# A change to a kernel

A Trainium2 kernel in Tile for eight cores. Each change is traced through the code before it is run; then its result is given, and at the end why.

## The inputs

From the reference program:

~~~python
D_MODEL = 1024
BATCH = 1
SEQ = 512
DEPTH = 1
CONV_A_WIDTH = 512
CONV_A_K = 3
DN_HEADS = 8
DN_DK = 128
DN_DV = 128
DN_CONV_K = 5
CHUNK = 64
DN_QK = DN_HEADS * DN_DK
DN_VW = DN_HEADS * DN_DV
N_BRANCH = 2
D_FF = 2816
N_MOD = 9
EPS = 1e-6
SPLIT_SIZES = (
    CONV_A_WIDTH,
    CONV_A_WIDTH,
    CONV_A_WIDTH,
    2 * DN_QK + DN_VW,
    DN_VW,
    4 * DN_HEADS,
    N_BRANCH * D_MODEL,
)
IN_COLS = sum(SPLIT_SIZES)
SPLIT_OFFSETS = tuple(int(v) for v in np.cumsum(SPLIT_SIZES)[:-1])
kernel_name = "bidir_hybrid_conv_gdn_macaron_adaln"
_drawn_inputs = setup_float32
def setup_float32(seed: int = 0) -> dict:
    key = jax.random.key(0)
    ks = jax.random.split(key, 24)
    L = DEPTH
    f32 = jnp.float32
    def nrm(k, shape, fan_in):
        return jax.random.normal(k, shape, f32) * (fan_in ** -0.5)
    def gain(k, shape):
        return 1.0 + 0.02 * jax.random.normal(k, shape, f32)
    def a_log(k):
        return jnp.log(jax.random.uniform(k, (L, DN_HEADS), f32, minval=1.0, maxval=16.0))
    def dt_bias(k):
        dt = jnp.exp(jax.random.uniform(k, (L, DN_HEADS), f32,
                                        minval=math.log(1e-3), maxval=math.log(1e-1)))
        return dt + jnp.log(-jnp.expm1(-dt))
    return {
        "x": jax.random.normal(ks[0], (BATCH, SEQ, D_MODEL), f32),
        "c": jax.random.normal(ks[1], (BATCH, D_MODEL), f32),
        "w_ada": nrm(ks[2], (L, D_MODEL, N_MOD * D_MODEL), D_MODEL),
        "b_ada": 0.02 * jax.random.normal(ks[3], (L, N_MOD * D_MODEL), f32),
        "norm_ffn1": gain(ks[4], (L, D_MODEL)),
        "w_ffn1_up": nrm(ks[5], (L, D_MODEL, 2 * D_FF), D_MODEL),
        "w_ffn1_down": nrm(ks[6], (L, D_FF, D_MODEL), D_FF),
        "norm_mix": gain(ks[7], (L, D_MODEL)),
        "w_in": nrm(ks[8], (L, D_MODEL, IN_COLS), D_MODEL),
        "conv_a": nrm(ks[9], (L, CONV_A_K, CONV_A_WIDTH), CONV_A_K),
        "conv_dn": nrm(ks[10], (L, DN_CONV_K, 2 * DN_QK + DN_VW), DN_CONV_K),
        "a_log_fwd": a_log(ks[11]),
        "dt_bias_fwd": dt_bias(ks[12]),
        "a_log_bwd": a_log(ks[13]),
        "dt_bias_bwd": dt_bias(ks[14]),
        "dn_norm": gain(ks[15], (L, DN_DV)),
        "w_a_out": nrm(ks[16], (L, CONV_A_WIDTH, D_MODEL), CONV_A_WIDTH),
        "w_b_out": nrm(ks[17], (L, DN_VW, D_MODEL), DN_VW),
        "w_out": nrm(ks[18], (L, D_MODEL, D_MODEL), D_MODEL),
        "norm_ffn2": gain(ks[19], (L, D_MODEL)),
        "w_ffn2_up": nrm(ks[20], (L, D_MODEL, 2 * D_FF), D_MODEL),
        "w_ffn2_down": nrm(ks[21], (L, D_FF, D_MODEL), D_FF),
        "norm_final": gain(ks[22], (D_MODEL,)),
    }
def setup_float32(seed=0):
    import zlib
    import numpy as np
    out = dict(_drawn_inputs(seed))
    spreads = {}
    factors = {'norm_ffn1': 5.49,
     'norm_mix': 2.816,
     'a_log_bwd': 2.843,
     'dn_norm': 45.808,
     'norm_ffn2': 22.89,
     'norm_final': 7.839}
    for name, (base, spread) in spreads.items():
        noise = np.random.default_rng([zlib.crc32(name.encode()), seed]).standard_normal(out[name].shape)
        drawn = base * np.exp(spread * noise) if base else spread * noise
        out[name] = __import__('jax').numpy.asarray(drawn.astype(out[name].dtype))
    for name, factor in factors.items():
        out[name] = (out[name] * factor).astype(out[name].dtype)
    return out
def setup_inputs():
    return {k: jnp.asarray(v).astype(jnp.bfloat16) for k, v in setup_float32(0).items()}
~~~

## The kernel

This version passes the check below. Parts that the changes do not touch are left out, as marked.

~~~python
import numpy as np
import ml_dtypes
import concourse.bass as bass
from concourse import mybir
BF = mybir.dt.bfloat16
F32 = mybir.dt.float32
AF = mybir.ActivationFunctionType
OP = mybir.AluOpType
GROUPS = [list(range(8))]
EPS = 1e-6
T = [34, 30]
N = [272, 240]
OFF = [0, 272]
TOFF = [0, 34]
HID = [(0, 128), (128, 128), (256, 96)]
def input_shard_spec():
    ax = ("core_a", "core_b", "hbm")
    return {k: (None, ax) for k in ("a_log_fwd", "a_log_bwd", "dt_bias_fwd", "dt_bias_bwd")}
def bcast(ap, axis, n):
    a = ap.unsqueeze(axis)
    shape = list(a.shape)
    shape[axis] = n
    return a.broadcast_to(shape)
def level_masks():
    r = np.arange(128)[:, None]
    c = np.arange(128)[None, :]
    m = np.zeros((128, 7, 2, 128), np.float32)
    for l in range(7):
        s = 1 << l
        same = (r // (2 * s)) == (c // (2 * s))
        up = same & ((r // s) % 2 == 0) & ((c // s) % 2 == 1)
        m[:, l, 0, :] = -up.astype(np.float32)
        m[:, l, 1, :] = -up.T.astype(np.float32)
    return m.reshape(128, 7 * 256).astype(ml_dtypes.bfloat16)
def kernel(tc, ins, outs):
    nc = tc.nc
    ET = mybir.EngineType
    with tc.manual_schedule(engines={ET.PE, ET.Activation, ET.DVE, ET.SP}):
        build(tc, ins, outs)
def build(tc, ins, outs):
    nc = tc.nc
    out = outs[0]
    V, S, G, PE = nc.vector, nc.scalar, nc.gpsimd, nc.tensor
# ... lines 44 to 58 left out
    with tc.sbuf_pool(name="sb", bufs=1) as sb, tc.sbuf_pool(name="wk", bufs=2) as wk, tc.psum_pool(name="pp", bufs=1) as pp:
        def psum(name, tag="ps"):
            return pp.tile([128, 512], F32, name=name, tag=tag, bufs=6 if tag == "ps" else 2)
        def psum16(name, tag="ps"):
            return pp.tile([128, 1024], BF, name=name, tag=tag, bufs=6 if tag == "ps" else 2)
        def st(shape, dt, name, tag=None):
            return sb.tile(shape, dt, name=name) if tag is None else sb.tile(shape, dt, name=name, tag=tag)
        def tmp(name, w=272, p=128):
            return wk.tile([p, w], F32, name=name, tag="f32a", bufs=8)
        def kp(ap):
            return ap.rearrange("(k p) c -> p k c", p=128)
        def ld(out_, in_):
            nc.sync.dma_start(out=out_, in_=in_)
        silu_set = lambda: S.preload_act_table_set("silu_and_others")
        ln_set = lambda: S.preload_act_table_set("natural_log_exp_and_others")
        def gather(src, dst, stream, pat):
            with tc.collective(replica_groups=GROUPS, shared_outs=[dst], sems=1, stream=stream) as cc:
                inc = cc.remote_dma_broadcast_einops(dst, src, remote_sem=cc.sems[0], repeat=pat)
                cc.wait_inc(cc.sems[0], inc, acquire=[dst])
        def a2a(src, dst, stream):
            with tc.collective(replica_groups=GROUPS, shared_outs=[dst], sems=1, stream=stream) as cc:
                inc = cc.remote_dma_broadcast_einops(dst, src, remote_sem=cc.sems[0], rearrange="R p S f -> S p R f")
                cc.wait_inc(cc.sems[0], inc, acquire=[dst])
        silu_set()
        cT = st([128, 8], BF, "cT")
        S.dma_start(out=cT[:], in_=ins["c"][0].rearrange("(p k) -> p k", p=128))
# ... lines 85 to 98 left out
        def load_nw(i, ap):
            ld(nw[:, i, :], ap.rearrange("(b p) -> p b", p=128))
# ... lines 101 to 103 left out
        def up_piece(t, src, k0, k1):
            v = kp(src)
            for j in range(2):
                ld(t[:, k0:k1, j, :], v[:, k0:k1, bass.ds(pid * 352 + 2816 * j, 352)])
        def load_dn(t, src):
            ld(t[:, 0:2, :], src[bass.ds(pid * 352, 256), :].rearrange("(m p) c -> p m c", p=128))
            ld(t[:96, 2, :], src[bass.ds(pid * 352 + 256, 96), :])
        def const_tile(val, name):
            t = st([128, 128], BF, name)
            G.memset(t[:], val)
            return t
# ... lines 115 to 118 left out
        ones_v = const_tile(1.0 / 128, "ones_v")
        ones_q = const_tile(1.0, "ones_q")
        ones_e = const_tile(128 * EPS, "ones_e")
        cact = st([128, 8], BF, "cact")
        S.activation(cact[:], cT[:], AF.Silu)
        ln_set()
        def matvec(w, nblk, bias, name):
            ps = psum("ps_" + name)
            for j in range(nblk):
                for k in range(8):
                    PE.matmul(ps[:, j:j + 1], lhsT=w[:, k, j * 128:(j + 1) * 128], rhs=cact[:, k:k + 1], start=(k == 0), stop=(k == 7))
            loc = st([128, nblk], F32, name + "_l")
            V.tensor_tensor(loc[:], ps[:, :nblk], bias[:], OP.add)
            full = st([128, 8, nblk], F32, name)
            gather(loc[:], full[:], name, "R p f -> S p R f")
            return full[:].rearrange("p r j -> p (r j)")
        ss = st([128, 4], F32, "ss")
        rs = st([128, 4], F32, "rs")
        u1 = [st([128, 8, N[h]], BF, f"u1_{h}", f"u13{h}") for h in range(2)]
        xn = st([128, 4, 1024], BF, "xn", "R4")
        pxa = [psum16(f"pxa{t}") for t in range(3)]
        pxb = [psum16(f"pxb{t}", "acc") for t in range(2)]
        wps = psum("wps")
        def warm(n):
            for _ in range(n):
                PE.matmul(wps[:], lhsT=ones_q[:], rhs=bcast(ones_q[:], 1, 4), start=True, stop=True)
        def xdst(b, h):
            if h == 0:
                return pxa[b // 3][:, (b % 3) * 272:(b % 3) * 272 + 272]
            return pxb[b // 4][:, (b % 4) * 240:(b % 4) * 240 + 240]
        def x_ss(t):
            if t % 2 == 0:
                S.activation(xn[:, t, :], xt[:, t, :], AF.Square, accum_out=ss[:, t:t + 1])
            else:
                V.scalar_tensor_tensor(xn[:, t, :], xt[:, t, :], 1.0, xt[:, t, :], OP.mult, OP.mult, accum_out=ss[:, t:t + 1])
        def x_rs(t):
            S.activation(rs[:, t:t + 1], ss[:, t:t + 1], AF.Ln, bias=epst[:, 0:1], scale=1.0 / 1024)
            S.activation(rs[:, t:t + 1], rs[:, t:t + 1], AF.Exp, scale=-0.5)
        def x_tr(t):
            V.tensor_scalar(xn[:, t, :], xt[:, t, :], rs[:, t:t + 1], None, OP.mult)
            for b in range(8):
                xb = xn[:, t, b * 128:(b + 1) * 128]
                if t < 2:
                    PE.transpose(xdst(b, 0)[:, t * 128:(t + 1) * 128], xb, ident[:])
                elif t == 2:
                    PE.transpose(xdst(b, 0)[:, 256:272], xb, ident[:, 0:16])
                else:
                    PE.transpose(xdst(b, 1)[:, 112:240], xb, ident[:])
        def x_tr2b():
            for b in range(8):
                PE.transpose(xdst(b, 1)[:, 0:112], xn[:, 2, b * 128:(b + 1) * 128], ident[:, 16:128])
# ... lines 170 to 173 left out
        ada2 = st([128, 8, 384], BF, "ada2")
        ld(ada2[:], wada[:, :, bass.ds(pid * 384 + 2048, 384)])
        bad2 = st([128, 3], BF, "bad2")
# ... lines 177 to 191 left out
        load_nw(1, ins["norm_mix"][0])
        warm(8)
        x_ss(0)
        x_rs(0)
        x_ss(1)
        x_tr(0)
        x_rs(1)
        x_ss(2)
        x_tr(1)
        x_rs(2)
        x_ss(3)
        x_tr(2)
        A1 = st([128, 8], F32, "A1")
        V.scalar_tensor_tensor(A1[:], m1[:, 8:16], 1.0, nw[:, 0, :], OP.add, OP.mult)
        sh1 = m1[:, 0:8]
        def u1_evac(h):
            for b in range(8):
                src = xdst(b, h)
                dst = u1[h][:, b, :]
                if b in (1, 4, 6):
                    S.activation(dst, src, AF.Identity, bias=sh1[:, b:b + 1], scale=A1[:, b:b + 1])
                else:
                    V.tensor_scalar(dst, src, A1[:, b:b + 1], sh1[:, b:b + 1], OP.mult, OP.add)
        u1_evac(0)
        x_rs(3)
        class Ffn:
            def __init__(f, name, rhs, wup, wd):
                f.name, f.rhs, f.wup, f.wd = name, rhs, wup, wd
                f.hT = [st([128, 3, N[h]], BF, f"{name}_hT{h}", f"hT{h}") for h in range(2)]
                f.bank = {}
            def mm(f, h, m, j, k):
                n = N[h]
                o, w = HID[m]
                p = f.bank[h, m, j]
                r = f.rhs(h, k)
                o_ = p[:w, :n] if len(r.shape) == 2 else p[:w, :n].rearrange("p (r t) -> p r t", r=8)
                PE.matmul(o_, lhsT=f.wup[:, k, j, o:o + w], rhs=r, start=(k == 0), stop=(k == 7))
            def alloc(f, h, m, tag="ps"):
                for j in range(2):
                    f.bank[h, m, j] = psum(f"{f.name}u{j}", tag)
            def act(f, h, m):
                n, w = N[h], HID[m][1]
                s1 = tmp("fs1")
                S.activation(s1[:w, :n], f.bank[h, m, 0][:w, :n], AF.Silu)
                V.tensor_tensor(f.hT[h][:w, m, :], s1[:w, :n], f.bank[h, m, 1][:w, :n], OP.mult)
            def up(f, h, m, tag="ps"):
                f.alloc(h, m, tag)
                for j in range(2):
                    for k in range(8):
                        f.mm(h, m, j, k)
                f.act(h, m)
            def up_k(f, h, hook, hook0):
                for m in range(3):
                    f.alloc(h, m)
                for k0 in (0, 4):
                    if k0 == 4:
                        hook0()
                    for m in range(3):
                        for j in range(2):
                            for k in range(k0, k0 + 4):
                                f.mm(h, m, j, k)
                        if k0 == 4 and m == 1:
                            hook()
                            f.act(h, 0)
                            f.act(h, 1)
                f.act(h, 2)
            def down_init(f, h):
                f.part = st([128, 8, 8 * T[h]], BF, f"{f.name}_part{h}", f"u13{h}")
                return f.part
            def down(f, h, b, gain):
                n, t = N[h], T[h]
                p = psum(f"{f.name}d")
                for m, (o, w) in enumerate(HID):
                    PE.matmul(p[:, :n], lhsT=f.wd[:w, m, b * 128:(b + 1) * 128], rhs=f.hT[h][:w, m, :], start=(m == 0), stop=(m == 2))
                src = p[:, :n].rearrange("p (s t) -> p s t", s=8)
                dst = f.part[:].rearrange("p s (b t) -> p s b t", b=8)[:, :, b, :]
                if b % 2 == 0:
                    V.tensor_scalar(dst, src, gain[:, b:b + 1], None, OP.mult)
                else:
                    S.activation(dst, src, AF.Identity, scale=gain[:, b:b + 1])
            def send(f, h):
                rc = st([128, 8, 8 * T[h]], BF, f"{f.name}_rc{h}", f"rc{h}")
                a2a(f.part[:], rc[:], f"{f.name}{h}")
                return rc
        def reduce8(h, rc, res, name):
            t, o = T[h], TOFF[h]
            p = psum(name)
            pv = p[:, :8 * t].rearrange("p (b t) -> p b t", b=8)
            for i, r in enumerate(res):
                PE.matmul(pv, lhsT=ident[:], rhs=r[:, :, o:o + t], start=(i == 0), stop=False)
            for r in range(8):
                PE.matmul(p[:, :8 * t], lhsT=ident[:], rhs=rc[:, r, :], start=False, stop=(r == 7))
            return pv
        class Norm:
            def __init__(f, src, n, A, sh, dst, sfx):
                f.n, f.sh, f.dst, f.sfx = n, sh, dst, sfx
                f.sq = wk.tile([128, 8, n], BF, name="nsq" + sfx, tag="nsq")
                S.activation(f.sq[:], src, AF.Square)
                f.ha = wk.tile([128, 8, n], F32, name="nha" + sfx, tag="f32a", bufs=8)
                V.tensor_tensor(f.ha[:], src, bcast(A, 2, n), OP.mult)
            def ones(f):
                f.p = psum("nps")
                for b in range(8):
                    PE.matmul(f.p[:, :f.n], lhsT=ones_d[:], rhs=f.sq[:, b, :], start=(b == 0), stop=(b == 7))
            def fin(f):
                n = f.n
                r = wk.tile([128, n], F32, name="nr" + f.sfx, tag="nr")
                S.activation(r[:], f.p[:, :n], AF.Ln, bias=epst[:, 0:1])
                S.activation(r[:], r[:], AF.Exp, scale=-0.5)
                if f.sh is None:
                    V.tensor_tensor(f.dst, f.ha[:], bcast(r[:], 1, 8), OP.mult)
                else:
                    t1 = wk.tile([128, 8, n], F32, name="nt" + f.sfx, tag="f32a", bufs=8)
                    V.tensor_tensor(t1[:], f.ha[:], bcast(r[:], 1, 8), OP.mult)
                    V.tensor_tensor(f.dst, t1[:], bcast(f.sh, 2, n), OP.add)
        def ffn_run(f, gain, res, red_hook, norm_args, after_norm, mid=lambda: None, sent1=lambda: None):
            rc = [None, None]
            f.down_init(0)
            f.up(1, 0, "acc")
            for b in range(8):
                f.down(0, b, gain)
            rc[0] = f.send(0)
            mid()
            f.up(1, 1)
            f.up(1, 2)
            ln_set()
            pv = reduce8(0, rc[0], res, f.name + "r0")
            nm = Norm(pv, T[0], *norm_args(0))
            f.down_init(1)
            f.down(1, 0, gain)
            f.down(1, 1, gain)
            nm.ones()
            red_hook(0, pv)
            nm.fin()
            after_norm(0)
            for b in range(2, 8):
                f.down(1, b, gain)
            rc[1] = f.send(1)
            sent1()
            pv = reduce8(1, rc[1], res, f.name + "r1")
            nm = Norm(pv, T[1], *norm_args(1))
            nm.ones()
            red_hook(1, pv)
            nm.fin()
            after_norm(1)
        win = ins["w_in"][0]
        winv = kp(win)
# ... lines 339 to 343 left out
        def ld_wdn(j):
            ld(wdn[:, j, :, :], winv[:, :, bass.ds(pid * 128 + 1536 + 1024 * j, 128)])
        f1 = Ffn("f1", lambda h, k: u1[h][:, k, :], up1, dn1)
        m2l = []
        def xb_tail():
            x_tr2b()
            x_tr(3)
            u1_evac(1)
            silu_set()
        f1.up_k(0, lambda: m2l.append(matvec(ada2, 3, bad2, "m2")), xb_tail)
        m2 = m2l[0]
        pxo = psum16("pxo", "acc")
        for b in range(8):
            PE.transpose(pxo[:, b * 64:(b + 1) * 64], xo[:, b * 128:(b + 1) * 128], ident[:64, :64])
        xoT = st([128, 8, 64], BF, "xoT")
        V.tensor_copy(xoT[:].rearrange("p b t -> p (b t)"), pxo[:, :512])
        g1 = st([128, 8], F32, "g1")
        V.tensor_scalar(g1[:], m2[:, 0:8], 0.5, None, OP.mult)
        sh2 = m2[:, 8:16]
        A2 = st([128, 8], F32, "A2")
        V.scalar_tensor_tensor(A2[:], m2[:, 16:24], 1.0, nw[:, 1, :], OP.add, OP.mult)
        V.memset(wcb[0:1, 0, 0:1], 0.0)
        ld(wcb[:, :, 64:96], winv[:, :, 5632:5664])
# ... lines 367 to 374 left out
        hres = st([128, 8, 64], F32, "hres")
        uo2 = [st([128, 8, T[h]], BF, f"u2o{h}") for h in range(2)]
        msk_n = st([128, 16, 128], BF, "msk")
        bad3 = st([128, 4], BF, "bad3")
        ada3 = st([128, 8, 512], BF, "ada3", "ada1")
        late = {}
        def f1_hook(h, pv):
            V.tensor_copy(hres[:, :, TOFF[h]:TOFF[h] + T[h]], pv)
            if h == 0:
                S.activation(nega[:], sc4[:, 0:2], AF.Exp)
                V.tensor_scalar(nega[:], nega[:], -1.0, None, OP.mult)
        def f1_sent():
            V.memset(msk_n[0:1, 0, 0:1], 0.0)
            ld(msk_n[:].rearrange("p a c -> p (a c)"), c_msk[:, :])
            for j in range(2):
                ld(wvc[:, :, j, :], winv[:, :, bass.ds(pid * 64 + 512 * (2 - j), 64)])
            step_a()
        def f1_after(h):
            gather(uo2[h][:], u2[h][:], f"u2{h}", "R p b t -> S p R b t")
            if h == 1:
                V.memset(ada3[0:1, 0, 0:1], 0.0)
                ld(ada3[:], wada[:, :, bass.ds(pid * 512 + 5120, 512)])
                ld(bad3[:], bada[bass.ds(pid * 512 + 5120, 512)].rearrange("(j p) -> p j", p=128))
                load_nw(2, ins["norm_ffn2"][0])
                load_nw(3, ins["norm_final"])
                wao = late["wao"] = st([128, 4, 1024], BF, "wao", "R4")
                ld(wao[:], kp(ins["w_a_out"][0]))
                wbo = late["wbo"] = st([128, 8, 1024], BF, "wbo", "R1")
                for k in range(0, 8, 4):
                    ld(wbo[:, k:k + 4, :], kp(ins["w_b_out"][0])[:, k:k + 4, :])
                wo = late["wo"] = st([128, 8, 1024], BF, "wo", "R2")
                for k in range(0, 8, 4):
                    ld(wo[:, k:k + 4, :], kp(ins["w_out"][0])[:, k:k + 4, :])
# ... lines 408 to 424 left out
        hdn = st([128, 1], F32, "hdn")
        def mix_consts():
            V.memset(wdn[0:1, 2, 0, 0:1], 0.0)
            ld_wdn(2)
# ... lines 429 to 436 left out
            for i in range(3):
                for j in range(2):
                    V.tensor_scalar(dga[:, i, j * 64:j * 64 + 64], ident[:64, :64], tapaf[:, i:i + 1], None, OP.mult)
            V.tensor_copy(dt2[:], sc4[:, 2:4])
            V.tensor_copy(hdn[:], dnn[:])
# ... lines 442 to 449 left out
        cbs = st([128, 512], BF, "cbs")
        msk = msk_n[:, 0:14, :]
        negm = msk_n[:, 14:16, :]
        SEG = [(0, 270), (270, 512)]
        fq = []
        def fill(n=1):
            while n > 0 and fq:
                if next(fq[0], "end") == "end":
                    fq.pop(0)
                else:
                    n -= 1
        def drain():
            while fq:
                fill(1)
        def proj(h, w, m, name, box):
            n = N[h]
            p = psum(name)
            box.append(p)
            for k in range(8):
                PE.matmul(p[:m, :n].rearrange("p (r t) -> p r t", r=8), lhsT=w(k), rhs=u2[h][:, :, k, :], start=(k == 0), stop=(k == 7))
                if k == 3:
                    yield
        def p_cbba(h):
            n, o = N[h], OFF[h]
            box = []
            yield from proj(h, lambda k: wcb[:, k, :], 96, "pcb", box)
            p = box[0]
            S.activation(baT[64:96, o:o + n], p[64:96, :n], AF.Copy)
            S.activation(cbs[0:64, o:o + n], p[0:64, :n], AF.Copy)
        def p_qkv(h, j):
            n, o = N[h], OFF[h]
            box = []
            yield from proj(h, lambda k: wdn[:, j, k, :], 128, "pqkv", box)
            p = box[0]
            if j == 0:
                S.activation(pre[j][:, 2 + o:2 + o + n], p[:, :n], AF.Copy)
            else:
                V.tensor_copy(pre[j][:, 2 + o:2 + o + n], p[:, :n])
            yield
        def conv_mm(h, j):
            s0, s1 = SEG[h]
            n = s1 - s0
            p = psum("cv")
            for i in range(5):
                PE.matmul(p[:, :n], lhsT=dg[:, j, i, :], rhs=pre[j][:, s0 + i:s1 + i], start=(i == 0), stop=(i == 4))
            return p
        def c_q(h):
            s0, s1 = SEG[h]
            p = conv_mm(h, 0)
            S.activation(yqT[:, s0:s1], p[:, :s1 - s0], AF.Silu)
            G.tensor_tensor(sqqT[:, s0:s1], yqT[:, s0:s1], yqT[:, s0:s1], OP.mult)
            yield
        def c_v(h):
            s0, s1 = SEG[h]
            p = conv_mm(h, 2)
            S.activation(yvT[:, s0:s1], p[:, :s1 - s0], AF.Silu)
            yield
        def p_z(h):
            n, o = N[h], OFF[h]
            box = []
            yield from proj(h, lambda k: wdn[:, 3, k, :], 128, "pz", box)
            zt = tmp("zt")
            S.activation(zt[:, :n], box[0][:, :n], AF.Silu)
            G.tensor_scalar(zw[:, o:o + n], zt[:, :n], hdn[:], None, OP.mult)
            yield
        def p_g(h, j):
            n, t, to = N[h], T[h], TOFF[h]
            box = []
            yield from proj(h, lambda k: wg[:, j, k, :], 128, "pg", box)
            gt = tmp("gt")
            S.activation(gt[:, :n], box[0][:, :n], AF.Tanh, scale=0.5)
            G.tensor_scalar(gpay[:, :, j, to:to + t], gt[:, :n].rearrange("p (s t) -> p s t", s=8), 0.5, 0.5, OP.mult, OP.add)
            yield
        def p_vc(h):
            n, o = N[h], OFF[h]
            box = []
            yield from proj(h, lambda k: wvc[:, k, :, :].rearrange("p j c -> p (j c)"), 128, "pvc", box)
            p = box[0]
            cvs = tmp("cvs", p=64)
            S.activation(cvs[:, :n], p[64:128, :n], AF.Copy)
            V.tensor_tensor(cpre[:, 1 + o:1 + o + n], cvs[:, :n], p[:64, :n], OP.mult)
            S.activation(cbs[64:128, o:o + n], cbs[0:64, o:o + n], AF.Copy)
            yield
        def conv_a():
            p = psum("cva")
            for i in range(3):
                PE.matmul(p[:, :512], lhsT=dga[:, i, :], rhs=cpre[:, i:i + 512], start=(i == 0), stop=(i == 2))
            for h in range(2):
                n, o, t, to = N[h], OFF[h], T[h], TOFF[h]
                V.tensor_tensor(gpay[:, :, 2, to:to + t], p[:, o:o + n].rearrange("p (s t) -> p s t", s=8),
                                cbs[:, o:o + n].rearrange("p (s t) -> p s t", s=8), OP.mult)
        def u4(ap):
            return ap.rearrange("p (u i) -> p u i", u=4)
        class Grp:
            def __init__(f, g):
                f.g = g
                f.cs = [2 * g, 2 * g + 1]
            def tile(f, shape, dt, name):
                return st(shape, dt, f"{name}{f.g}")
            def ks(f, t, c):
                o = f.cs[c] * 128
                return t[:, o:o + 128]
            def dec_a(f):
# ... lines 553 to 557 left out
                f.xs = wk.tile([128, 4, 2], F32, name="xs")
                V.tensor_scalar(f.xs[:, 0:2, :], pv[:, 0:2, :], -1.0, None, OP.mult)
                V.tensor_tensor(f.xs[:, 2:4, :], pv[:, 2:4, :], bcast(dt2[:], 2, 2), OP.add)
                f.ax = wk.tile([128, 4, 2], F32, name="ax")
# ... lines 562 to 564 left out
                sp = wk.tile([128, 4, 2], F32, name="sp")
                V.scalar_tensor_tensor(sp[:], f.xs[:], 0.0, f.ax[:], OP.max, OP.add)
                f.gg = f.tile([128, 2, 2], F32, "gg")
                V.tensor_tensor(f.gg[:], sp[:, 2:4, :], bcast(nega[:], 2, 2), OP.mult)
                f.beta = f.tile([128, 2, 2], F32, "beta")
                S.activation(f.beta[:], sp[:, 0:2, :], AF.Exp, scale=-1.0)
            def dec_b(f):
                f.pgc = psum("pgc")
                for d in range(2):
                    PE.matmul(f.pgc[:, d * 2:d * 2 + 2], lhsT=tri_t[:, d, :], rhs=f.gg[:, d, :], start=True, stop=True)
                f.pgb = psum("pgb")
                for u in range(4):
                    PE.matmul(f.pgb[:, u * 128:(u + 1) * 128], lhsT=f.gg[:, u // 2, u % 2:u % 2 + 1].broadcast_to([128, 128]), rhs=tri_t[:, u // 2, :], start=(u == 0), stop=False, skip_group_check=True)
            def dec_c(f):
                f.gc = f.tile([128, 4], F32, "gc")
                V.tensor_copy(f.gc[:], f.pgc[:, :4])
                f.e1 = wk.tile([128, 4, 128], F32, name="e1", bufs=1)
            def e1_ts(f, u):
                V.tensor_scalar(f.e1[:, u, :], f.pgb[:, u * 128:(u + 1) * 128], f.gc[:, u:u + 1], 0.0, OP.subtract, OP.max)
            def dec_d(f):
                S.activation(f.e1[:], f.e1[:], AF.Exp, scale=-1.0)
                f.egc = wk.tile([128, 4], F32, name="egc")
                S.activation(f.egc[:], f.gc[:], AF.Exp)
            def front(f):
                h = f.g
                s0, s1 = SEG[h]
                m = s1 - s0
                yield from p_cbba(h)
                yield from p_qkv(h, 1)
                f.dec_a()
                yield "k"
                yield 2
                p = conv_mm(h, 1)
                xm = tmp("xm")
                V.tensor_scalar(xm[:, :m], p[:, :m], -80.0, None, OP.max)
                sg = tmp("sg")
                S.activation(sg[:, :m], xm[:, :m], AF.Exp, scale=-1.0)
                S.activation(sg[:, :m], sg[:, :m], AF.Ln, bias=1.0)
                S.activation(sg[:, :m], sg[:, :m], AF.Exp, scale=-1.0)
                f.dec_b()
                f.dec_c()
                f.e1_ts(0)
                f.e1_ts(1)
                yk = tmp("yk")
                V.tensor_tensor(yk[:, :m], xm[:, :m], sg[:, :m], OP.mult)
                sq = wk.tile([128, 272], BF, name="sqk")
                V.tensor_tensor(sq[:, :m], yk[:, :m], yk[:, :m], OP.mult)
                yield 3
                p2 = psum("kss")
                PE.matmul(p2[:, :m], lhsT=ones_q[:], rhs=sq[:, :m], start=True, stop=True)
                r = tmp("rk")
                S.activation(r[:, :m], p2[:, :m], AF.Ln, bias=epst[:, 0:1])
                S.activation(r[:, :m], r[:, :m], AF.Exp, scale=-0.5)
                f.e1_ts(2)
                f.e1_ts(3)
                f.dec_d()
                V.tensor_tensor(knT[:, s0:s1], yk[:, :m], r[:, :m], OP.mult)
                yield 2
                pk = psum("pkk")
                for c in range(2):
                    PE.matmul(pk[:, c * 128:(c + 1) * 128], lhsT=f.ks(knT, c), rhs=f.ks(knT, c), start=True, stop=True)
                f.A = f.tile([128, 2, 2, 128], BF, "A")
                f.X = f.tile([128, 2, 2, 128], BF, "X")
                f.T = f.tile([128, 2, 2, 128], BF, "T")
                f.acc = [psum(f"acc{d}", "acc") for d in range(2)]
                for d in range(2):
                    for c in range(2):
                        V.scalar_tensor_tensor(f.A[:, d, c, :], pk[:, c * 128:(c + 1) * 128], f.beta[:, d, c:c + 1], f.e1[:, d * 2 + c, :], OP.mult, OP.mult)
                    V.tensor_tensor(f.T[:, d], f.A[:, d], bcast(msk[:, 1 - d, :], 1, 2), OP.mult)
                    yield 1
                    PE.matmul(f.acc[d][:].rearrange("p (u i) -> p u i", u=4), lhsT=ident[:], rhs=bcast(ident[:], 1, 4), start=True, stop=False, skip_group_check=True)
                    for c in range(2):
                        PE.matmul(f.acc[d][:, c * 128:(c + 1) * 128], lhsT=f.T[:, d, c, :], rhs=ident[:], start=False, stop=False, skip_group_check=True)
                    PE.matmul(f.acc[d][:, 256:512], lhsT=ident[:], rhs=f.T[:, d].rearrange("p c i -> p (c i)"), start=False, stop=False, skip_group_check=True)
                    S.activation(f.X[:, d].rearrange("p c i -> p (c i)"), f.acc[d][:, :256], AF.Copy)
                    S.activation(f.T[:, d].rearrange("p c i -> p (c i)"), f.acc[d][:, 256:], AF.Copy)
            def post(f):
                f.bkg = wk.tile([128, 4], F32, name="bkg")
                V.tensor_tensor(f.bkg[:], f.egc[:], f.beta[:].rearrange("p d c -> p (d c)"), OP.mult)
                ptk = psum16("ptk")
                for c in range(2):
                    PE.transpose(ptk[:, c * 128:(c + 1) * 128], f.ks(knT, c), ident[:])
                kv = ptk[:, :256].rearrange("p (c i) -> p c i", c=2)
                f.krow = f.tile([128, 2, 128], BF, "krow")
                S.activation(f.krow[:], kv, AF.Copy)
                f.kbg = f.tile([128, 2, 2, 128], BF, "kbg")
                for d in range(2):
                    G.tensor_tensor(f.kbg[:, d], f.krow[:], bcast(f.bkg[:, d * 2:d * 2 + 2], 2, 128), OP.mult)
                yield
                f.egr = f.tile([128, 4, 128], F32, "egr")
                S.activation(f.egr[:], u4(f.pgb[:]), AF.Exp)
                for d in range(2):
                    PE.matmul(f.pgb[:, d * 256:(d + 1) * 256].rearrange("p (c i) -> p c i", c=2), lhsT=ident[:], rhs=bcast(negm[:, d, :], 1, 2), start=False, stop=True, skip_group_check=True)
                f.e2 = f.tile([128, 4, 128], F32, "e2")
                f.ngc = f.tile([128, 4], F32, "ngc")
                V.tensor_scalar(f.ngc[:], f.gc[:], -1.0, None, OP.mult)
                yield
                for u in range(4):
                    S.activation(f.e2[:, u, :], f.pgb[:, u * 128:(u + 1) * 128], AF.Exp, bias=f.ngc[:, u:u + 1])
                    if u % 2 == 1:
                        yield
                f.ktl = f.tile([128, 2, 2, 128], BF, "ktl")
                for d in range(2):
                    li = 127 if d == 0 else 0
                    for c in range(2):
                        G.tensor_scalar(f.ktl[:, d, c, :], f.krow[:, c, :], f.e2[:, d * 2 + c, li:li + 1], None, OP.mult)
                yield
            def vpart(f):
                ptv = psum16("ptv")
                for c in range(2):
                    PE.transpose(ptv[:, c * 128:(c + 1) * 128], f.ks(yvT, c), ident[:])
                f.vb = f.tile([128, 2, 2, 128], BF, "vb")
                for d in range(2):
                    V.tensor_tensor(f.vb[:, d], ptv[:, :256].rearrange("p (c i) -> p c i", c=2), bcast(f.beta[:, d, :], 2, 128), OP.mult)
                yield
            def qpart(f):
                pq = psum("pqk")
                for c in range(2):
                    PE.matmul(pq[:, c * 128:(c + 1) * 128], lhsT=f.ks(knT, c), rhs=f.ks(yqT, c), start=True, stop=True)
                f.at = f.tile([128, 2, 2, 128], BF, "at")
                V.tensor_tensor(f.at[:], bcast(pq[:, :256].rearrange("p (c i) -> p c i", c=2), 1, 2), f.e2[:].rearrange("p (d c) i -> p d c i", d=2), OP.mult)
                f.qg = f.tile([128, 2, 2, 128], BF, "qg")
                o = f.cs[0] * 128
                G.tensor_tensor(f.qg[:], bcast(yqT[:, o:o + 256].rearrange("p (c i) -> p c i", c=2), 1, 2),
                                f.egr[:].rearrange("p (d c) i -> p d c i", d=2), OP.mult)
                yield
            def inv(f, l, d):
                s = 1 << l
                def cut(ap, par):
                    return ap.rearrange("p c (a z j) -> p c a z j", z=2, j=s)[:, :, :, par, :]
                pc = 1 - d
                p = psum("inv")
                pv = p[:, :128].rearrange("p (c a j) -> p c a j", c=2, j=s)
                for c in range(2):
                    PE.matmul(pv[:, c], lhsT=f.A[:, d, c, :], rhs=f.X[:, d, c, :].rearrange("p (a z j) -> p a z j", z=2, j=s)[:, :, pc, :], start=True, stop=True)
                V.tensor_tensor(cut(zP[l][:, d], pc), pv, cut(bcast(msk[:, 2 * l + d, :], 1, 2), pc), OP.mult)
            def upd(f, l, d):
                s = 1 << l
                pc = 1 - d
                P = zP[l][:, d]
                xa = f.acc[d][:, 0:256].rearrange("p (c i) -> p c i", c=2)
                ta = f.acc[d][:, 256:512].rearrange("p (c i) -> p c i", c=2)
                def cut(ap, par):
                    return ap.rearrange("p c (a z j) -> p c a z j", z=2, j=s)[:, :, :, par, :]
                for c in range(2):
                    PE.matmul(cut(xa, pc)[:, c], lhsT=f.T[:, d, c, :], rhs=cut(P, pc)[:, c], start=False, stop=(l == 6), skip_group_check=True)
                if l < 6:
                    for c in range(2):
                        PE.matmul(cut(ta, d)[:, c], lhsT=P[:, c, :], rhs=cut(f.T[:, d], d)[:, c], start=False, stop=(l == 5), skip_group_check=True)
                if d == 0:
                    S.activation(cut(f.X[:, d], pc), cut(xa, pc), AF.Copy)
                    if l < 6:
                        V.tensor_copy(cut(f.T[:, d], d), cut(ta, d))
                else:
                    V.tensor_copy(cut(f.X[:, d], pc), cut(xa, pc))
                    if l < 6:
                        S.activation(cut(f.T[:, d], d), cut(ta, d), AF.Copy)
            def chain(f):
                for l in range(1, 7):
                    f.inv(l, 0)
                    f.inv(l, 1)
                    fill()
                    f.upd(l, 0)
                    f.upd(l, 1)
                    fill()
            def wt(f):
                f.wtn = f.tile([128, 2, 2, 128], BF, "wtn")
                for d in range(2):
                    p = psum("pw")
                    for c in range(2):
                        PE.matmul(p[:, c * 128:(c + 1) * 128], lhsT=f.kbg[:, d, c, :], rhs=f.X[:, d, c, :], start=True, stop=True)
                    dst = f.wtn[:, d].rearrange("p c i -> p (c i)")
                    if d == 0:
                        V.tensor_scalar(dst, p[:, :256], -1.0, None, OP.mult)
                    else:
                        S.activation(dst, p[:, :256], AF.Copy, scale=-1.0)
        Sst = [[None] * 4, [None] * 4]
        vns = [[None] * 4, [None] * 4]
        grp = [Grp(0), Grp(1)]
        def scan_step(d, s):
            c = s if d == 0 else 3 - s
            g, cc = grp[c // 2], c % 2
            p = psum("pvn")
            PE.matmul(p[:, :128], lhsT=g.X[:, d, cc, :], rhs=g.vb[:, d, cc, :], start=True, stop=(s == 0))
            if s > 0:
                PE.matmul(p[:, :128], lhsT=g.wtn[:, d, cc, :], rhs=Sst[d][s - 1][:], start=False, stop=True)
            vn = st([128, 128], BF, f"vn{d}{s}")
            if d == 0:
                V.tensor_copy(vn[:], p[:, :128])
            else:
                S.activation(vn[:], p[:, :128], AF.Copy)
            vns[d][c] = vn
            if s < 3:
                p2 = psum("pst2")
                PE.matmul(p2[:, :128], lhsT=g.ktl[:, d, cc, :], rhs=vn[:], start=True, stop=True)
                sn = st([128, 128], BF, f"S{d}{s}")
                if s == 0:
                    V.tensor_copy(sn[:], p2[:, :128])
                else:
                    li = 127 if d == 0 else 0
                    V.scalar_tensor_tensor(sn[:], Sst[d][s - 1][:], g.egr[:, d * 2 + cc, li:li + 1], p2[:, :128], OP.mult, OP.add)
                Sst[d][s] = sn
# ... lines 767 to 782 left out
        def out_fin(g, po):
            sq = wk.tile([128, 256], BF, name="osq")
            S.activation(sq[:], po[:, :256], AF.Square)
            t0 = g * 256
            y1 = tmp("oy1")
            V.tensor_tensor(y1[:, :256], po[:, :256], zw[:, t0:t0 + 256], OP.mult)
            pm = psum("pom")
            PE.matmul(pm[:, :256], lhsT=ones_e[:], rhs=sqqT[:, t0:t0 + 256], start=True, stop=False)
            PE.matmul(pm[:, :256], lhsT=ones_v[:], rhs=sq[:], start=False, stop=True)
            r = tmp("orr")
            S.activation(r[:, :256], pm[:, :256], AF.Ln, bias=epst[:, 1:2])
            S.activation(r[:, :256], r[:, :256], AF.Exp, scale=-0.5)
            if g == 0:
                V.tensor_tensor(yb[:, 0:7, 0:34], y1[:, 0:238].rearrange("p (s t) -> p s t", t=34), r[:, 0:238].rearrange("p (s t) -> p s t", t=34), OP.mult)
                V.tensor_tensor(yb[:, 7, 0:18], y1[:, 238:256], r[:, 238:256], OP.mult)
            else:
                V.tensor_tensor(yb[:, 7, 18:34], y1[:, 0:16], r[:, 0:16], OP.mult)
                V.tensor_tensor(yb[:, :, 34:64], y1[:, 16:256].rearrange("p (s t) -> p s t", t=30), r[:, 16:256].rearrange("p (s t) -> p s t", t=30), OP.mult)
        def run(gen):
            for x in gen:
                if x:
                    fill(x)
        gown = st([128, 8, 3, 64], BF, "gown")
        def gates():
            conv_a()
            a2a(gpay[:].rearrange("p s a t -> p s (a t)"), gown[:].rearrange("p s a t -> p s (a t)"), "gates")
            up2 = late["up2"] = st([128, 8, 2, 352], BF, "up2", "W")
            dn2 = late["dn2"] = st([128, 3, 1024], BF, "dn2", "dn")
            up_piece(up2, ins["w_ffn2_up"][0], 0, 8)
            load_dn(dn2, ins["w_ffn2_down"][0])
            yield
        fr0 = grp[0].front()
        def step_a():
            for x in fr0:
                if x == "k":
                    break
        ffn_run(f1, g1, [xoT], f1_hook, lambda h: (A2[:], sh2, uo2[h][:], f"a{h}"), f1_after, mix_consts, f1_sent)
        fq += [p_qkv(0, 0), p_qkv(0, 2), p_vc(0)]
        run(fr0)
        drain()
        fq += [grp[0].post(), grp[1].front(), p_qkv(1, 0), p_qkv(1, 2), p_vc(1)]
        grp[0].chain()
        grp[0].wt()
        drain()
        fq += [grp[1].post()]
        drain()
        silu_set()
        fq += [c_v(0), c_q(0), c_v(1), grp[0].vpart(), grp[0].qpart(), c_q(1), grp[1].vpart(), grp[1].qpart(), p_g(0, 0), p_g(0, 1),
               p_z(0), p_g(1, 0), p_g(1, 1), p_z(1), gates()]
        grp[1].chain()
        grp[1].wt()
        scan_step(0, 0)
        fill(2)
        scan_step(0, 1)
        drain()
        ln_set()
        scan_step(1, 0)
        scan_step(0, 2)
        scan_step(1, 1)
        scan_step(0, 3)
        m3 = matvec(ada3, 4, bad3, "m3")
        scan_step(1, 2)
        po1 = out_mm(1)
        scan_step(1, 3)
        out_fin(1, po1)
        po0 = out_mm(0)
        out_fin(0, po0)
        yr = st([128, 8, 64], BF, "yr")
        a2a(yb[:], yr[:], "yb")
        A3 = st([128, 8], F32, "A3")
        V.scalar_tensor_tensor(A3[:], m3[:, 16:24], 1.0, nw[:, 2, :], OP.add, OP.mult)
        g2, sh3 = m3[:, 0:8], m3[:, 8:16]
        g3 = st([128, 8], F32, "g3")
        V.tensor_scalar(g3[:], m3[:, 24:32], 0.5, None, OP.mult)
        nf = st([128, 8], F32, "nf")
        V.tensor_copy(nf[:], nw[:, 3, :])
# ... lines 859 to 862 left out
        V.tensor_copy(yaT[64:128, :, :], gv[64:128, :, 1, 2, :])
        pza = psum("pza")
        for m in range(8):
            for r in range(4):
                PE.matmul(pza[:, m * 64:(m + 1) * 64], lhsT=wao[:, r, m * 128:(m + 1) * 128], rhs=yaT[:, r, :], start=(r == 0), stop=(r == 3))
        mga = st([128, 8, 64], F32, "mga")
        V.tensor_tensor(mga[:], pza[:].rearrange("p (b t) -> p b t", b=8), gown[:, :, 0, :], OP.mult)
        pzb = psum("pzb")
        for m in range(8):
            for r in range(8):
                PE.matmul(pzb[:, m * 64:(m + 1) * 64], lhsT=wbo[:, r, m * 128:(m + 1) * 128], rhs=yr[:, r, :], start=(r == 0), stop=(r == 7))
        mgb = st([128, 8, 64], F32, "mgb", "mo")
        V.tensor_tensor(mgb[:], pzb[:].rearrange("p (b t) -> p b t", b=8), gown[:, :, 1, :], OP.mult)
        mg = st([128, 8, 64], BF, "mg")
        V.tensor_tensor(mg[:], mgb[:], mga[:], OP.add)
        pwo = psum("pwo")
        for m in range(8):
            for r in range(8):
                PE.matmul(pwo[:, m * 64:(m + 1) * 64], lhsT=wo[:, r, m * 128:(m + 1) * 128], rhs=mg[:, r, :], start=(r == 0), stop=(r == 7))
        mo = st([128, 8, 64], F32, "mo", "mo")
        V.tensor_tensor(mo[:], pwo[:].rearrange("p (b t) -> p b t", b=8), bcast(g2, 2, 64), OP.mult)
        h2 = st([128, 8, 64], F32, "h2")
        V.tensor_tensor(h2[:], mo[:], hres[:], OP.add)
        h2h = st([128, 8, 64], BF, "h2h")
        h2l = st([128, 8, 64], BF, "h2l")
        u3 = [st([128, 8, 8, T[h]], BF, f"u3_{h}", f"u13{h}") for h in range(2)]
        uo3 = [st([128, 8, T[h]], BF, f"u3o{h}") for h in range(2)]
        for h in range(2):
            nm = Norm(h2[:, :, TOFF[h]:TOFF[h] + T[h]], T[h], A3[:], sh3, uo3[h][:], f"b{h}")
            nm.ones()
            nm.fin()
            gather(uo3[h][:], u3[h][:], f"u3{h}", "R p b t -> S p R b t")
        silu_set()
        S.activation(h2h[:], h2[:], AF.Copy)
        V.tensor_tensor(h2l[:], h2[:], h2h[:], OP.subtract)
        f2 = Ffn("f2", lambda h, k: u3[h][:, :, k, :], late["up2"], late["dn2"])
        yf = [st([128, 8, T[h]], BF, f"yf{h}") for h in range(2)]
        outv = out[0]
        def f2_after(h):
            t = T[h]
            pf = psum16("pf")
            for b in range(8):
                PE.transpose(pf[:t, b * 128:(b + 1) * 128], yf[h][:, b, :], ident[:])
            yrow = st([t, 1024], BF, f"yrow{h}", f"xo{h}")
            V.tensor_copy(yrow[:, :512], pf[:t, :512])
            S.activation(yrow[:, 512:], pf[:t, 512:], AF.Copy)
            fin = st([t, 8, 1024], BF, f"fin{h}", f"R{h + 1}")
            gather(yrow[:], fin[:], f"fin{h}", "R p f -> S p R f")
            nc.sync.dma_start(out=outv[OFF[h]:OFF[h] + N[h], :].rearrange("(r t) c -> t r c", r=8), in_=fin[:])
# ... lines 912 to 915 left out
~~~

## The check

Each version is built for the chip and then run in the instruction-level simulator with its race detector on. The run must end, and the outputs must be finite and agree with the reference within bounds. A version can fail by a data race, a semaphore race, a deadlock, NaN or inf, wrong values, a read of memory that it has not written, or a refusal by the build. The simulator fills memory that was never written with NaN and refuses most reads of bytes that still belong to an earlier tile. Tile gives a tile its slot at its first write; tiles of one tag take their slots in the order in which the code first writes them, while other ready work may be reordered; a deadlock over slots is found when the kernel is built.

## Change 1, to the kernel above

~~~diff
--- before.py
+++ after.py
@@ -122,13 +122,15 @@
         cact = st([128, 8], BF, "cact")
         S.activation(cact[:], cT[:], AF.Silu)
         ln_set()
-        def matvec(w, nblk, bias, name):
-            ps = psum("ps_" + name)
+        def matvec(w, nblk, bias, name, bank=None):
+            ps = psum("ps_" + name) if bank is None else bank
+            o = 0 if bank is None else 500
             for j in range(nblk):
                 for k in range(8):
-                    PE.matmul(ps[:, j:j + 1], lhsT=w[:, k, j * 128:(j + 1) * 128], rhs=cact[:, k:k + 1], start=(k == 0), stop=(k == 7))
+                    PE.matmul(ps[:, o + j:o + j + 1], lhsT=w[:, k, j * 128:(j + 1) * 128], rhs=cact[:, k:k + 1],
+                              start=(k == 0 and bank is None), stop=(k == 7), skip_group_check=(bank is not None))
             loc = st([128, nblk], F32, name + "_l")
-            V.tensor_tensor(loc[:], ps[:, :nblk], bias[:], OP.add)
+            V.tensor_tensor(loc[:], ps[:, o:o + nblk], bias[:], OP.add)
             full = st([128, 8, nblk], F32, name)
             gather(loc[:], full[:], name, "R p f -> S p R f")
             return full[:].rearrange("p r j -> p (r j)")
@@ -138,10 +140,10 @@
         xn = st([128, 4, 1024], BF, "xn", "R4")
         pxa = [psum16(f"pxa{t}") for t in range(3)]
         pxb = [psum16(f"pxb{t}", "acc") for t in range(2)]
-        wps = psum("wps")
-        def warm(n):
+        def warm(n, w=4):
+            p = psum("wps")
             for _ in range(n):
-                PE.matmul(wps[:], lhsT=ones_q[:], rhs=bcast(ones_q[:], 1, 4), start=True, stop=True)
+                PE.matmul(p[:, :w * 128], lhsT=ones_q[:], rhs=bcast(ones_q[:], 1, w), start=True, stop=True)
         def xdst(b, h):
             if h == 0:
                 return pxa[b // 3][:, (b % 3) * 272:(b % 3) * 272 + 272]
@@ -199,7 +201,6 @@
         x_ss(2)
         x_tr(1)
         x_rs(2)
-        x_ss(3)
         x_tr(2)
         A1 = st([128, 8], F32, "A1")
         V.scalar_tensor_tensor(A1[:], m1[:, 8:16], 1.0, nw[:, 0, :], OP.add, OP.mult)
@@ -213,6 +214,7 @@
                 else:
                     V.tensor_scalar(dst, src, A1[:, b:b + 1], sh1[:, b:b + 1], OP.mult, OP.add)
         u1_evac(0)
+        x_ss(3)
         x_rs(3)
         class Ffn:
             def __init__(f, name, rhs, wup, wd):
@@ -304,7 +306,7 @@
                     t1 = wk.tile([128, 8, n], F32, name="nt" + f.sfx, tag="f32a", bufs=8)
                     V.tensor_tensor(t1[:], f.ha[:], bcast(r[:], 1, 8), OP.mult)
                     V.tensor_tensor(f.dst, t1[:], bcast(f.sh, 2, n), OP.add)
-        def ffn_run(f, gain, res, red_hook, norm_args, after_norm, mid=lambda: None, sent1=lambda: None):
+        def ffn_run(f, gain, res, red_hook, norm_args, after_norm, mid=lambda: None, sent1=lambda: None, nwarm=6):
             rc = [None, None]
             f.down_init(0)
             f.up(1, 0, "acc")
@@ -328,6 +330,7 @@
                 f.down(1, b, gain)
             rc[1] = f.send(1)
             sent1()
+            warm(nwarm)
             pv = reduce8(1, rc[1], res, f.name + "r1")
             nm = Norm(pv, T[1], *norm_args(1))
             nm.ones()
@@ -350,7 +353,7 @@
             x_tr(3)
             u1_evac(1)
             silu_set()
-        f1.up_k(0, lambda: m2l.append(matvec(ada2, 3, bad2, "m2")), xb_tail)
+        f1.up_k(0, lambda: m2l.append(matvec(ada2, 3, bad2, "m2", f1.bank[0, 0, 0])), xb_tail)
         m2 = m2l[0]
         pxo = psum16("pxo", "acc")
         for b in range(8):
@@ -388,6 +391,7 @@
             ld(msk_n[:].rearrange("p a c -> p (a c)"), c_msk[:, :])
             for j in range(2):
                 ld(wvc[:, :, j, :], winv[:, :, bass.ds(pid * 64 + 512 * (2 - j), 64)])
+            warm(4)
             step_a()
         def f1_after(h):
             gather(uo2[h][:], u2[h][:], f"u2{h}", "R p b t -> S p R b t")
@@ -453,6 +457,8 @@
         SEG = [(0, 270), (270, 512)]
         fq = []
         def fill(n=1):
+            if not fq:
+                warm(1, 2)
             while n > 0 and fq:
                 if next(fq[0], "end") == "end":
                     fq.pop(0)
@@ -626,18 +632,25 @@
                 f.A = f.tile([128, 2, 2, 128], BF, "A")
                 f.X = f.tile([128, 2, 2, 128], BF, "X")
                 f.T = f.tile([128, 2, 2, 128], BF, "T")
-                f.acc = [psum(f"acc{d}", "acc") for d in range(2)]
                 for d in range(2):
                     for c in range(2):
                         V.scalar_tensor_tensor(f.A[:, d, c, :], pk[:, c * 128:(c + 1) * 128], f.beta[:, d, c:c + 1], f.e1[:, d * 2 + c, :], OP.mult, OP.mult)
                     V.tensor_tensor(f.T[:, d], f.A[:, d], bcast(msk[:, 1 - d, :], 1, 2), OP.mult)
-                    yield 1
+                yield 2
+            def front_b(f):
+                f.acc = [psum(f"acc{d}", "acc") for d in range(2)]
+                for d in range(2):
                     PE.matmul(f.acc[d][:].rearrange("p (u i) -> p u i", u=4), lhsT=ident[:], rhs=bcast(ident[:], 1, 4), start=True, stop=False, skip_group_check=True)
                     for c in range(2):
                         PE.matmul(f.acc[d][:, c * 128:(c + 1) * 128], lhsT=f.T[:, d, c, :], rhs=ident[:], start=False, stop=False, skip_group_check=True)
                     PE.matmul(f.acc[d][:, 256:512], lhsT=ident[:], rhs=f.T[:, d].rearrange("p c i -> p (c i)"), start=False, stop=False, skip_group_check=True)
-                    S.activation(f.X[:, d].rearrange("p c i -> p (c i)"), f.acc[d][:, :256], AF.Copy)
-                    S.activation(f.T[:, d].rearrange("p c i -> p (c i)"), f.acc[d][:, 256:], AF.Copy)
+                    xd, td = f.X[:, d].rearrange("p c i -> p (c i)"), f.T[:, d].rearrange("p c i -> p (c i)")
+                    if d == 0:
+                        S.activation(xd, f.acc[d][:, :256], AF.Copy)
+                        V.tensor_copy(td, f.acc[d][:, 256:])
+                    else:
+                        V.tensor_copy(xd, f.acc[d][:, :256])
+                        S.activation(td, f.acc[d][:, 256:], AF.Copy)
             def post(f):
                 f.bkg = wk.tile([128, 4], F32, name="bkg")
                 V.tensor_tensor(f.bkg[:], f.egc[:], f.beta[:].rearrange("p d c -> p (d c)"), OP.mult)
@@ -719,8 +732,8 @@
                     V.tensor_copy(cut(f.X[:, d], pc), cut(xa, pc))
                     if l < 6:
                         S.activation(cut(f.T[:, d], d), cut(ta, d), AF.Copy)
-            def chain(f):
-                for l in range(1, 7):
+            def chain(f, l0, l1):
+                for l in range(l0, l1):
                     f.inv(l, 0)
                     f.inv(l, 1)
                     fill()
@@ -816,20 +829,23 @@
             for x in fr0:
                 if x == "k":
                     break
-        ffn_run(f1, g1, [xoT], f1_hook, lambda h: (A2[:], sh2, uo2[h][:], f"a{h}"), f1_after, mix_consts, f1_sent)
+        ffn_run(f1, g1, [xoT], f1_hook, lambda h: (A2[:], sh2, uo2[h][:], f"a{h}"), f1_after, mix_consts, f1_sent, 2)
         fq += [p_qkv(0, 0), p_qkv(0, 2), p_vc(0)]
         run(fr0)
         drain()
-        fq += [grp[0].post(), grp[1].front(), p_qkv(1, 0), p_qkv(1, 2), p_vc(1)]
-        grp[0].chain()
+        grp[0].front_b()
+        fq += [grp[1].front(), grp[0].post(), p_qkv(1, 2), p_qkv(1, 0), p_vc(1)]
+        grp[0].chain(1, 7)
+        drain()
+        grp[1].front_b()
         grp[0].wt()
-        drain()
         fq += [grp[1].post()]
+        grp[1].chain(1, 3)
         drain()
         silu_set()
         fq += [c_v(0), c_q(0), c_v(1), grp[0].vpart(), grp[0].qpart(), c_q(1), grp[1].vpart(), grp[1].qpart(), p_g(0, 0), p_g(0, 1),
                p_z(0), p_g(1, 0), p_g(1, 1), p_z(1), gates()]
-        grp[1].chain()
+        grp[1].chain(3, 7)
         grp[1].wt()
         scan_step(0, 0)
         fill(2)
@@ -849,6 +865,7 @@
         out_fin(0, po0)
         yr = st([128, 8, 64], BF, "yr")
         a2a(yb[:], yr[:], "yb")
+        warm(6)
         A3 = st([128, 8], F32, "A3")
         V.scalar_tensor_tensor(A3[:], m3[:, 16:24], 1.0, nw[:, 2, :], OP.add, OP.mult)
         g2, sh3 = m3[:, 0:8], m3[:, 8:16]
@@ -875,6 +892,7 @@
         V.tensor_tensor(mgb[:], pzb[:].rearrange("p (b t) -> p b t", b=8), gown[:, :, 1, :], OP.mult)
         mg = st([128, 8, 64], BF, "mg")
         V.tensor_tensor(mg[:], mgb[:], mga[:], OP.add)
+        warm(3)
         pwo = psum("pwo")
         for m in range(8):
             for r in range(8):
@@ -892,6 +910,7 @@
             nm.ones()
             nm.fin()
             gather(uo3[h][:], u3[h][:], f"u3{h}", "R p b t -> S p R b t")
+            warm(5)
         silu_set()
         S.activation(h2h[:], h2[:], AF.Copy)
         V.tensor_tensor(h2l[:], h2[:], h2h[:], OP.subtract)
~~~

### Trace

1. The hunks, in order.
 - `matvec` gains `bank`: with a bank it writes columns 500 onward, with `start` never set.
 - `warm` takes a fresh tile of tag "ps" at each call and a width.
 - `x_ss(3)` moves behind `u1_evac(0)`.
 - `ffn_run` gains `warm(nwarm)` before the second reduce.
 - m2 uses `f1.bank[0, 0, 0]`.
 - `f1_sent` gains `warm(4)`; `fill` warms when `fq` is empty.
 - `front` loses its tail to `front_b`, which owns the two "acc" tiles and splits the copies between S and V.
 - `chain` takes level bounds, and the schedule of groups is reordered.
 - Further warms stand after `a2a(yb...)`, after `mg` and in the u3 loop.

2. m2 in a shared bank. Do the stale bits of columns 500 to 502 corrupt the sum? `f1.bank[0,0,0]` is written by `mm(0,0,0,k)` at columns 0:272, w = 128, with `start=(k == 0)`. The Trainium skill's PSUM page states that such a matmul clears the bits of the whole 2 KiB bank on each quadrant written; 128 output partitions are all four quadrants. The next seven matmuls set bits only at columns 0:271. At the hook, j=0, k=0 writes column 500 with the bit clear and overwrites; k=1..7 accumulate; columns 501 and 502 repeat this. Column 502 lies below 512. The sum is right.

3. Is the host bank's group finished, and is it still live? The hook fires at `k0 == 4 and m == 1`, after m=0 has run k=4..7 for both j, so `stop` was met. `f.act(h, 0)` comes after the hook, so the tile is still owned. The V read of 500:503 and the S read of 0:272 share one tracked tile, which Tile orders by bank. No start=True matmul lies between the clearing one and the matvec. The operands of `loc` are one PSUM input and one SBUF bias, legal on VectorE. The six up banks still fill the tag, but no seventh is needed now.

4. `warm`. Does a tile that nobody reads hold a slot? Its only accessors are PE matmuls, so it becomes free after them. w=4 writes 512 columns from [128,4,128]; w=2 writes `p[:, :256]` from [128,2,128], 256 elements each. The writes are start=True and `ones_q` is set by the memset before. At `warm(8)` no later tile needs the old name `wps` in a printed line; lines 177 to 191 are left out.

5. `x_ss(3)`. t=3 is odd, so V writes `xn[:, 3, :]` and `ss[:, 3:4]`. `x_rs(3)` follows directly and reads `ss[:, 3:4]`. `x_tr(3)`, in `xb_tail`, rewrites `xn[:, 3]` later. `u1_evac(0)` reads only pxa, which `x_tr(2)` completed at columns 256:272. Nothing in between needs column 3.

6. The yields. `fr0` stops at "k" in `step_a`. `run(fr0)` then receives 2, 3, 2, 2. The queue of three generators has 2+2+2 yields: six steps are left, then 4, then 1, then none during the third fill, whose loop ends on `fq` empty. The fourth fill meets an empty `fq` and issues `warm(1, 2)`. All queued q, v and vc work of half 0 is done, and the following `drain` is empty.

7. `front_b(0)`. Who writes its inputs? `f.T` for d=0,1 is written in `front` before the last `yield 2`, and run(fr0) exhausts it. In `front_b` PE writes identity with start=True over 512 columns, then adds T transposed and T. The copies read `acc[d]` and overwrite `f.X`, `f.T`. S and V both read one bank: is this the collision the PSUM page warns of? Both are accesses of the one tile `f.acc[d]`, so Tile serialises them. The rewrite of `f.T[:, d]` is a tracked write after the matmuls' reads. The values for d=0 and d=1 are as before; only engines differ.

8. The "acc" slots, 2. `front_b(0)` takes both; the f1 up tiles of tag "acc" were read by `act` long before. `grp[1].front()` no longer touches acc, so it may run inside chain(0). `front_b(1)` comes after `chain(1, 7)`: its PE write waits for the l=6 copies on S and V, which stand earlier on those queues and wait for nothing later. No cycle.

9. The queue in chain(0): l=1..6 gives 12 fills. `front(1)` yields 1 (p_cbba), 2 (p_qkv), then "k", 2, 3, 2, 2, eight in all. Fills 1 to 8 run it; fill 9 pops it and reaches the first yield of `post(0)`; fill 12 reaches its fourth. `drain` finishes post(0), then p_qkv(1,2), p_qkv(1,0), p_vc(1). So `kbg`, read by `grp[0].wt()`, exists, as does `f.T` of group 1 for `front_b(1)`.

10. Do longer lifetimes exhaust slots? `pgb` of group 0 now lives across all of `front(1)`, so both pgb tiles hold 2 of 6 "ps" slots. Beside them, in code order, stand at most one half-finished proj tile and an inv tile or two whose V read is already written, plus pgc, kss, pkk or ptk, each read before the next phase. Every freeing read precedes the waiting PE write in code order. If slots were taken in strict rotation this would need another look: in the old order pgb0 is followed by pqkv, pvc, kss, pkk, inv and a second inv, which would already collide with pgb0 before post. The free-pool allocation removes that case.

11. The wk tiles. `egc` has two buffers: egc0 is read in `post(0)`, after egc1 is written, so exactly two are live. `e1` has one buffer, and group 0 last reads it in building A, before `front(1)` starts. `beta`, `gc`, `gg` have per-group names. `dec_a` is left out in part and no conclusion rests on it.

12. The bits of `pgb0` over the longer wait: no other matmul writes that bank while the tile lives, so the negm matmul still accumulates onto set bits. `e1_ts` reads precede it in code order.

13. Group 1: `chain(1, 3)` runs four fills of `post(1)`, which has five yields; `drain` ends it before `silu_set`. Its Exp calls thus stay under the ln set. `chain(3, 7)` covers l=3..6, with `stop` at 5 and 6 unchanged. Its eight fills reach c_v, c_q, c_v, vpart(0), qpart(0), c_q, vpart(1), qpart(1), one yield each. `scan_step(0, 0)` needs vb and ktl of group 0: both exist. `scan_step(0, 1)` needs wtn0, written earlier. Steps at chunks 2 and 3 follow `drain` and wt(1). The zP tiles are still used by one group at a time.

14. The convolutions: `c_v(0)` reads pre up to column 273, and p_qkv(0,2) writes up to 273. c_v(1) follows p_qkv(1,2); swapping it with p_qkv(1,0) crosses no dependence. `cpre` is complete before `gates`.

15. The late warms take a "ps" slot when few are live: `po0` and `po1` are consumed before `warm(6)`, `nps` before `warm(5)`, and r0 of `ffn_run` before `warm(nwarm)`. `out_mm` is left out, and its results are printed as consumed by `out_fin`.

16. Weighing: no fault was followed to a failure. The riskiest new access is the start=False sum at columns 500:503, closed by `start=(k == 0)` of the host bank's full-height matmul, which clears the whole bank, with the group stopped before the hook. Next is the long life of pgb0, closed by the slot count of step 10. The forecast is a pass, with the hidden lines and slot policy as the remaining doubt.

Verdict before the run: it passes the check (chance of passing: 86 in 100).

### Result

The version passed the check.

## Why change 1 passed

A near version deadlocked:

~~~text
concourse.bass_interp.DeadlockException: Deadlock detected!
Tile fin0_2107 (needed by I-2109, InstRemoteDMABroadcastHostgenTriggerAnt from kernel.py::75) is waiting for a slot of tag 'R1' of pool 'sb' (bufs=1); all of that tag's slots are held by wbo_777.
Tile acc0_1049 (needed by I-1062, InstMatmult from kernel.py::641) is waiting for a slot of tag 'acc' of pool 'pp' (bufs=2); all of that tag's slots are held by acc0_862, acc1_863.
Tile up2_1477 (needed by I-1479, InstDMACopy from kernel.py::71) is waiting for a slot of tag 'W' of pool 'sb' (bufs=1); all of that tag's slots are held by wall_260.
[cut]
~~~

From that version to this one:

~~~diff
--- before.py
+++ after.py
@@ -633,16 +633,23 @@
                 f.X = f.tile([128, 2, 2, 128], BF, "X")
                 f.T = f.tile([128, 2, 2, 128], BF, "T")
-                f.acc = [psum(f"acc{d}", "acc") for d in range(2)]
                 for d in range(2):
                     for c in range(2):
                         V.scalar_tensor_tensor(f.A[:, d, c, :], pk[:, c * 128:(c + 1) * 128], f.beta[:, d, c:c + 1], f.e1[:, d * 2 + c, :], OP.mult, OP.mult)
                     V.tensor_tensor(f.T[:, d], f.A[:, d], bcast(msk[:, 1 - d, :], 1, 2), OP.mult)
-                    yield 1
+                yield 2
+            def front_b(f):
+                f.acc = [psum(f"acc{d}", "acc") for d in range(2)]
+                for d in range(2):
                     PE.matmul(f.acc[d][:].rearrange("p (u i) -> p u i", u=4), lhsT=ident[:], rhs=bcast(ident[:], 1, 4), start=True, stop=False, skip_group_check=True)
                     for c in range(2):
                         PE.matmul(f.acc[d][:, c * 128:(c + 1) * 128], lhsT=f.T[:, d, c, :], rhs=ident[:], start=False, stop=False, skip_group_check=True)
                     PE.matmul(f.acc[d][:, 256:512], lhsT=ident[:], rhs=f.T[:, d].rearrange("p c i -> p (c i)"), start=False, stop=False, skip_group_check=True)
-                    S.activation(f.X[:, d].rearrange("p c i -> p (c i)"), f.acc[d][:, :256], AF.Copy)
-                    S.activation(f.T[:, d].rearrange("p c i -> p (c i)"), f.acc[d][:, 256:], AF.Copy)
+                    xd, td = f.X[:, d].rearrange("p c i -> p (c i)"), f.T[:, d].rearrange("p c i -> p (c i)")
+                    if d == 0:
+                        S.activation(xd, f.acc[d][:, :256], AF.Copy)
+                        V.tensor_copy(td, f.acc[d][:, 256:])
+                    else:
+                        V.tensor_copy(xd, f.acc[d][:, :256])
+                        S.activation(td, f.acc[d][:, 256:], AF.Copy)
             def post(f):
                 f.bkg = wk.tile([128, 4], F32, name="bkg")
@@ -827,6 +834,9 @@
         run(fr0)
         drain()
+        grp[0].front_b()
         fq += [grp[1].front(), grp[0].post(), p_qkv(1, 2), p_qkv(1, 0), p_vc(1)]
         grp[0].chain(1, 7)
+        drain()
+        grp[1].front_b()
         grp[0].wt()
         fq += [grp[1].post()]
~~~

The easiest place to break was the two slots of tag "acc". The change runs `grp[1].front()` as filler inside `grp[0].chain(1, 7)`, while group 0's `f.acc` tiles are still read and written by `upd` up to l=6. Had `front` kept its tail, group 1's first identity matmul would ask for an "acc" slot in the middle of that chain.

This version moves that tail into `front_b`. `grp[1].front_b()` stands after `grp[0].chain(1, 7)` and `drain()`, so every access of group 0's acc precedes it in code order, and both slots can be released first.

The near version had the same reordered queue but kept `f.acc = [psum(f"acc{d}", "acc") for d in range(2)]` and its matmuls in `front`. Its message names the result: `acc0_1049`, needed by I-1062, an InstMatmult, waits while `acc0_862` and `acc1_863` hold the tag. These are group 1's tile and group 0's pair: only `front` makes tiles of these names, group 0's runs first, and line 641 of the near version, counted from the hunk header, is the identity matmul. The matmul stood on PE ahead of group 0's remaining level matmuls, and the slots are freed only after those matmuls and the S and V copies that read their results. That PE order closes the cycle follows from the manual schedule over PE and the message. The waits on R1 and W likely follow from the same stall.

On a chip. No chip run of this version is shown, and a pass in the simulator leaves that open.

The trace in hindsight. The forecast was right. Step 8 decided it: `front(1)` "no longer touches acc", and `front_b(1)` follows the chain. Step 9's eight yields and twelve fills recount correctly.

Step 11 holds: group 0 last reads `e1` where `f.A` is built, and `e2` is a separate tile. Step 7 is loose in "overwrite `f.X`": the copies in `front_b` are the first write of `f.X`, which changes nothing. Step 10's list of live tiles leaves out the `cv` tile of `conv_mm`, whose V read is likewise written before the next phase.

Step 13 holds too: `c_v`, `c_q`, `vpart` and `qpart` yield once each, a fill of one stops at that yield, and the ended generator is popped on the next call, so the count of eight is right.

The pass settles the slot doubt of step 10, which rested on slots coming from a free pool and not in strict rotation. Steps 4 and 15 touched left-out lines.

To carry over. When a generator is moved to run as filler inside a chain that keeps PSUM accumulators open, check whether it first writes a tile of the accumulators' tag. If all slots are held by that chain and a manual schedule fixes the engine's order, put the write after the chain's last access in code order.
